# A change to a kernel

A Trainium2 kernel in raw Bass. Each change is traced through the code before it is run; then its result is given, and at the end why.

## The inputs

From the reference program:

~~~python
D_MODEL = 2048
BATCH = 1
SEQ = 256
DEPTH = 1
GRID_W = 64
CTX_LEN = 256
EPS = 1e-6
RWKV_HEADS = 16
RWKV_HEAD = 64
RWKV_DIM = RWKV_HEADS * RWKV_HEAD
DECAY_LORA = 96
AAA_LORA = 96
GATE_LORA = 256
N_DIR = 2
DECAY_SCALE = math.exp(-0.5)
LNX_EPS = 64e-5
MLA_HEADS = 16
Q_LORA = 512
KV_LORA = 512
QK_NOPE = 128
QK_ROPE = 64
V_HEAD = 128
ROPE_THETA = 10000.0
ATTN_SCALE = (QK_NOPE + QK_ROPE) ** -0.5
Q_BLOCK = 128
D_FF = 5632
CONV_W = 3
N_BRANCH = 2
RWKV_IN = 3 * RWKV_DIM + N_DIR * DECAY_LORA + N_DIR * AAA_LORA + GATE_LORA
MLA_IN = Q_LORA + KV_LORA + QK_ROPE
GATE_IN = N_BRANCH * D_MODEL
D_IN = RWKV_IN + MLA_IN + GATE_IN
RWKV_SPLITS = [RWKV_DIM, 2 * RWKV_DIM, 3 * RWKV_DIM,
               3 * RWKV_DIM + N_DIR * DECAY_LORA,
               3 * RWKV_DIM + N_DIR * (DECAY_LORA + AAA_LORA)]
DEPTH_2 = 2
D_POOL = D_MODEL // 2
D_ATTN = D_MODEL // 2
D_MIX = D_POOL + D_ATTN
POOL_WINDOWS = (2, 4, 8, 16)
N_POOL_GROUPS = len(POOL_WINDOWS)
O_POOL_V = 0
def setup_inputs(seed=0):
    out = dict(first_inputs(seed))
    for name, value in second_inputs(seed + 1).items():
        if name != "x":
            out[name + "_2"] = value
    return out
def setup_inputs(seed=0):
    import zlib
    import numpy as np
    out = dict(_drawn_inputs(seed))
    spreads = {}
    factors = {'norm_mix_pre': 4.66,
     'norm_mix_post': 8.0,
     'norm_ffn_pre': 6.715,
     'norm_ffn_post': 8.0,
     'rwkv_k_k': 46.211,
     'rwkv_k_a': 6.018,
     'rwkv_lnx_w': 38.494,
     'rwkv_lnx_b': 37.079,
     'mla_q_norm': 8.0,
     'mla_kv_norm': 8.0,
     'gate_b': 8.0,
     'ffn_conv_b': 8.0,
     'norm_w_2': 4.159,
     'pool_scale_2': 6.495,
     'q_norm_w_2': 8.0,
     'k_norm_w_2': 8.0,
     'lambda_q1_2': 3.711,
     'lambda_k1_2': 23.709,
     'lambda_k2_2': 7.969,
     'subln_w_2': 42.324}
    for name, (base, spread) in spreads.items():
        noise = np.random.default_rng([zlib.crc32(name.encode()), seed]).standard_normal(out[name].shape)
        drawn = base * np.exp(spread * noise) if base else spread * noise
        out[name] = __import__('jax').numpy.asarray(drawn.astype(out[name].dtype))
    for name, factor in factors.items():
        out[name] = (out[name] * factor).astype(out[name].dtype)
    return out
~~~

## The kernel

This version passes the check below. Parts that the changes do not touch are left out, as marked.

~~~python
from contextlib import ExitStack
import numpy as np
import concourse.bass as bass
from concourse import mybir
F32 = mybir.dt.float32
F32R = mybir.dt.float32r
ACT = mybir.ActivationFunctionType
ALU = mybir.AluOpType
AX = mybir.AxisListType
P = 128
D = 2048
DC = D // P
TOK = 256
# ... lines 14 to 30 left out
LA = 3
# ... lines 32 to 34 left out
PHASES = [("ckv", 1, 16, 4, 3), ("kpe", 1, 16, 1, 0), ("cq", 1, 16, 4, 3), ("mla", 8, 8, 7, 7),
          ("kv", 4, 16, 4, 3), ("r", 2, 16, 4, 3), ("lora", 1, 16, 4, 3), ("gl", 1, 16, 2, 1),
          ("rwkv", 8, 0, 0, 0), ("gate", 8, 16, 4, 3), ("rproj", 4, 8, 4, 3), ("mproj", 4, 16, 4, 3),
          ("wout", 4, 16, 4, 3), ("ffn0", 1, 32, 8, 6), ("ffn", 10, 48, 8, 18), ("ffn1", 1, 16, 0, 12)]
# ... lines 39 to 48 left out
C0, B0, D1 = _bases()
# ... lines 50 to 64 left out
CONST = [("ident", 128), ("ones", 128), ("bones", 128), ("bmean", 128), ("sel", 8), ("eps", 2), ("one", 1),
# ... lines 66 to 81 left out
def constants():
# ... lines 83 to 99 left out
    put("one", np.ones((P, 1), np.float32))
# ... lines 101 to 138 left out
def at(labels, label, it=0, base=0):
# ... lines 140 to 142 left out
        self.eng, self.sem, self.n = eng, sem, 0
    def then(self, ins):
        ins.then_inc(self.sem, 1)
        self.n += 1
        self.eng.wait_ge(self.sem, self.n)
def build(nc, A, out):
    ctx = ExitStack()
    with ctx:
        def sem(name):
            return ctx.enter_context(nc.semaphore(name))
# ... lines 153 to 155 left out
        psum = ctx.enter_context(nc.psum_tensor("psum", [P, 8, 512], F32))
        PS = [psum[:, i, :] for i in range(8)]
# ... lines 158 to 175 left out
        spare = sb("spare", [P, 1], 69.625)
# ... lines 177 to 267 left out
        wo = sb("wo", [P, DC, TOK], D0 + 64)
# ... lines 269 to 272 left out
        nsqw = sb("nsqw", [P, 2, 4, TOK], D0 + 105.75)
        nsqy = sb("nsqy", [P, 4, 4, TOK], D0 + 16)
# ... lines 275 to 282 left out
        yffn = sb("yffn", [P, DC, TOK], D0 + 64)
# ... lines 284 to 309 left out
        def C(name, a=0, b=None):
            w = dict(CONST)[name]
            return con[:, COFF[name] + a:COFF[name] + (w if b is None else b)]
# ... lines 313 to 318 left out
        ident, ones, bones, bmean, rot = C("ident"), C("ones"), C("bones"), C("bmean"), C("rot")
        cos, sin = C("cos"), C("sin")
# ... lines 321 to 326 left out
        blk_done = sem("blk_done")
        blk_free = sem("blk_free")
# ... lines 329 to 342 left out
        n_sq = sem("n_sq")
        n_mm = sem("n_mm")
# ... lines 345 to 382 left out
        RW_PE += ["B04", "P10", "w1", "B14", "a0", "X04", "Y04", "tk1", "X14", "Y14", "a1"]
        RW_PE += ["B05", "P11", "kx", "Y05", "B15", "bon", "Y15", "g"]
        RW_PE += ["WU0", "WU1", "GH0", "Q", "GH1", "Z01", "Z11", "al0"] + scan_steps("YZ")[2:]
        RW_ACT = ["v", "ta0", "X01", "Y01", "tb0", "X11", "Y11", "sq", "X02", "Y02", "tk0", "X12", "Y12", "sd", "kn"]
        RW_ACT += ["ta1", "X03", "Y03", "tb1", "w0", "X13", "Y13", "P10", "w1", "a0", "nx", "X04", "Y04", "tk1", "X14", "Y14", "a1", "E0"]
        RW_ACT += ["P11", "Y05", "Y15", "gs", "E1", "WU0", "WU1", "yc", "dc"]
        RW_DVE = ["I1", "B01", "B11", "ar0", "B02", "B12", "ce", "ar1", "B03", "B13", "rc", "out", "L0", "B04", "B14", "L1", "kd"]
        RW_DVE += ["B05", "kk", "B15", "bv", "bt", "abk0", "W0", "W1", "abk1", "GH0", "Q", "GH1"] + scan_steps("I0", "rs")
        LAST_PE, LAST_ACT, LAST_DVE = ["mn", "vr"], ["sd"], ["ce", "out"]
        RW_END = len(FIRST_DVE) + 8 * len(RW_DVE) + len(LAST_DVE)
        SCAN = [[0, 1, 2, 3, 4, 5, 6, 7], [3, 2, 1, 0, 7, 6, 5, 4]]
        s_hi = sem("s_hi")
        s_lo = sem("s_lo")
        mg_done = sem("mg_done")
# ... lines 397 to 402 stand in the diff
        u_hi = sem("u_hi")
        u_lo = sem("u_lo")
        crow_in = sem("crow_in")
        hcon_in = sem("hcon_in")
        rotw_ok = sem("rotw_ok")
        x2_saved = sem("x2_saved")
        x2_in = sem("x2_in")
        pw_in = sem("pw_in")
        lam_pr, lam_mm, lam_e, lam_ok = sem("lam_pr"), sem("lam_mm"), sem("lam_e"), sem("lam_ok")
        xp_zero = sem("xp_zero")
        pl_done = sem("pl_done")
        pw_mm = sem("pw_mm")
        pm_done = sem("pm_done")
        sg_done = sem("sg_done")
# ... lines 417 to 431 left out
        for l in range(2):
# ... lines 433 to 440 left out
            for k in range(32):
                for u in units_at(l, k, 3):
                    AT_PE[l] += [f"PV{u}"]
                    AT_ACT[l] += [f"o{UNITS[l][u][0]}"] if last_of(l, u) else []
                for u in units_at(l, k, 2):
                    AT_PE[l] += [f"T{u}"]
                    AT_ACT[l] += [f"aT{u}"]
                AT_DVE[l] += [f"a{u}" for u in units_at(l, k, 1)]
                for u in units_at(l, k, 0):
                    AT_PE[l] += [f"S{u}"]
                    AT_DVE[l] += [f"mx{u}"]
                    AT_ACT[l] += [f"e{u}"]
            AT_PE[l] += ["no"] + [f"co{h}" for h in range(4)]
# ... lines 454 to 461 stand in the diff
            return buf.rearrange("p (s t) -> p s t", t=TOK) if len(dst.shape) == 3 else buf
        rkv = nc.dram_tensor("rkv", (24, P, T2), F32, kind="Internal").ap()
        o_keep = nc.dram_tensor("o_keep", (P, 16, TOK), F32, kind="Internal").ap()
        cond_keep = nc.dram_tensor("cond_keep", (P, 2, D), F32, kind="Internal").ap()
        x2_keep = nc.dram_tensor("x2_keep", (P, DC, T2), F32, kind="Internal").ap()
        block = ctx.enter_context(nc.Block())
        @block.sync
        def _(sp):
            def seg(view, c0, lc0, nch):
                for r in range(nch // 2):
                    lc = lc0 + 2 * r
                    src = view(r)
                    c = c0 + lc
# ... lines 475 to 513 left out
            for name, w in (("rproj", "w_rwkv_proj"), ("mproj", "w_mla_proj"), ("wout", "w_out")):
# ... lines 515 to 518 left out
            def down(row0, row1, c0, lc0):
                for n in range(4):
                    seg(lambda r: A["w_down"][bass.ds((row0, row1)[r], 256), n * N:n * N + N].rearrange("(a p) n -> p a n", p=P),
                        c0, lc0 + 4 * n, 4)
            seg(cols(A["w_gate"], 0), C0["ffn0"], 0, 16)
            seg(cols(A["w_val"], 0), C0["ffn0"], 16, 16)
            with sp.Fori(0, 10) as it:
# ... lines 526 to 528 left out
                down(r0, r1, c, 16)
                seg(cols(A["w_val"], col), c, 32, 16)
            down(10 * N, 10 * N + 256, C0["ffn1"], 0)
# ... lines 532 to 692 left out
        def _(pe):
# ... lines 694 to 706 left out
            def ada_final(g, cond):
                pe.wait_ge(ada_out, g + 1)
                for m in range(4):
                    mm = pe.matmul(PS[4][:, 256 + 2 * m:258 + 2 * m], ada_sb[:, (m % 2) * P:(m % 2) * P + P],
                                   C("sel", 4 * cond + 2 * (m // 2), 4 * cond + 2 * (m // 2) + 2), start=True, stop=True)
# ... lines 712 to 742 left out
            def total(n, j, of, src, bank=5, squares=None):
                if squares:
                    pe.wait_ge(n_sq, Q0[n] + squares)
                if j == 0:
                    pe.wait_ge(n_std, R0[n])
                pe.matmul(PS[bank][:, 0:src.shape[-1]], ones, src, start=(j == 0), stop=(j == of - 1)).then_inc(n_mm, 1)
# ... lines 749 to 758 left out
            for g in range(5):
                head_group(g)
                head_final(g)
                if g == 1:
                    pe.wait_ge(n_add, DC - 1)
                    total(XT, 0, 1, nacc0[:, :])
# ... lines 765 to 769 left out
            def key_steps(k):
# ... lines 771 to 774 left out
                if 3 <= k < 7:
                    total(CKV, k - 3, 4, nsq1[:, (k - 3) % 2, :], 5, k - 2)
# ... lines 777 to 832 left out
            for it in range(8):
# ... lines 834 to 839 left out
                def key_between(k):
                    for j in range(4 if it == 0 and k == 0 else 0):
                        total(CQ, j, 4, nsq1[:, j % 2, 0:TOK], 5, j + 1)
# ... lines 843 to 874 left out
            def key_norms(done, ready):
                ready()
                for b in range(4):
                    mm = pe.matmul(PS[6][:, 2 * b:2 * b + 2], kk[:, blk(b)], C("hsel"), start=True, stop=True)
# ... lines 879 to 1140 left out
                    pe.wait_ge(rw_act, RW_ACT_END)
                    pe.matmul(PS[7][:, 0:TOK], bmean, yacc[:, :], start=True, stop=True).then_inc(rw_pe, 1)
                if k == 2:
                    pe.wait_ge(rw_dve, at(LAST_DVE, "ce", 0, RW_DVE_END))
                    pe.matmul(PS[7][:, 0:TOK], bmean, fin[:, 1, :], start=True, stop=True).then_inc(rw_pe, 1)
            seg(C0["gate"], 0, 16, B0["gate"], 4, h1, each=gate_free, between=last_norm)
            for it in range(1, 8):
                if it == 1:
                    pe.wait_ge(rw_dve, RW_END)
                    pe.wait_ge(rw_act, RW_ACT_END + 1)
                seg(C0["gate"] + it * 16, 0, 16, B0["gate"] + it * 4, 4, h1_far if it % 2 else h1, back=4)
            for name, n, xh, xl, split in (("rproj", 8, yhi, ylo, (0, 2)), ("mproj", 16, ohi, olo, (4 + 7, 16))):
                for it in range(4):
                    x_ = rows(lambda k: xh[:, k, :], lambda k: xl[:, k, :], TOK, bank=it % 2 * 4)
# ... lines 1155 to 1161 stand in the diff
            out_steps(3)
            for k in range(DC):
                total(X1, k, DC, nsq3[:, k % 2, :], 5, k + 1)
            f1 = rows(lambda k: fhi[:, k, :], lambda k: flo[:, k, :], TOK)
            f1_up = rows(lambda k: fhi[:, k, :], lambda k: flo[:, k, :], TOK, 4)
            ud = [rows(lambda k: uhi[:, k, :], lambda k: ulo[:, k, :], TOK, b) for b in (4, 0)]
            def down(c0, lc0, g, gate_b=None):
                pe.wait_ge(u_lo, g * 4 + 4)
                free = [False, gate_b is not None and (lambda m: pe.wait_ge(blk_free, gate_b + m + 1)),
                        lambda m: pe.wait_ge(dn_free, g * 16 + m + 1), lambda m: pe.wait_ge(dn_free, g * 16 + 4 + m + 1)]
                for n in range(4):
                    seg(c0, lc0 + 4 * n, 4, 0, 4, ud[n % 2], free[n])
            seg(C0["ffn0"], 0, 16, B0["ffn0"], 4, f1, ready=DC + 8)
            seg(C0["ffn0"], 16, 16, B0["ffn0"] + 4, 4, f1_up, False)
            for it in range(10):
                c, b = C0["ffn"] + it * 48, B0["ffn"] + it * 8
                seg(c, 0, 16, b, 4, f1, False, between=lambda k: k == 3 and pe.wait_ge(blk_free, b))
                down(c, 16, it, b)
                seg(c, 32, 16, b + 4, 4, f1_up, lambda m: pe.wait_ge(dn_free, it * 16 + 8 + m + 1),
# ... lines 1181 to 1189 stand in the diff
            for g in range(4):
                context_steps(g)
            for k in range(DC):
                total(X2, k, DC, nsq6[:, k % 2, 0:TOK], 5, 4 + k + 1)
            for l in range(2):
                if l == 1:
                    pe.wait_ge(n_add, DC - 1 + 11)
                    total(X3, 0, 5, nacc6[:, :])
                    for q in range(4):
                        total(X3, q + 1, 5, nsq6[:, q % 2, :], 5, 13 + q)
                hl = h2 if l == 0 else h1
                T = T2 if l == 0 else TOK
                t0 = T2 - T
                if l == 0:
                    pe.wait_ge(dn_free, 176)
# ... lines 1205 to 1318 left out
        def _(act):
            own = Own(act, act_own)
            def hi(c0, lcs, width=N):
                for lc in lcs:
                    c = c0 + lc
                    if lc % 2 == 0:
                        act.wait_ge(raw_in[(lc // 2) % RAW], 2 * c0 + 16 * (lc // 8 + 1))
                    if not isinstance(c, int) or c >= HL:
                        act.wait_ge(w_used, c - HL + 1)
                    act.activation(whi[:, lc % HL, 0:width], raw[:, (lc // 2) % RAW, lc % 2, 0:width], ACT.Copy).then_inc(w_hi, 1)
            def ada_take(g):
                act.wait_ge(ada_used, g * 8 + 8)
                act.activation(ada_sb[:, :], PS[4][:, 0:256], ACT.Copy).then_inc(ada_out, 1)
            def block_done(c_end, d0, m, nblk):
                if m < nblk - 1:
                    act.wait_ge(blk_done, d0 + m + 1)
                else:
                    act.wait_ge(w_used, c_end)
            na, nf, nt = [0], [0], [0]
            def square(n, j, src, dst):
                if j >= 2:
                    act.wait_ge(n_mm, M0[n] + j - 1)
                act.activation(dst, src, ACT.Square).then_inc(n_sq, 1)
            def root(n, dst, bank, width, steps=None):
                act.wait_ge(n_mm, M0[n + 1] if steps is None else M0[n] + steps)
                act.activation(dst, PS[bank][:, 0:dst.shape[-1]], ACT.Sqrt, bias=C("eps", 0, 1), scale=1.0 / width).then_inc(n_std, 1)
            def split(n, T, buf, dst):
                for k in range(n):
                    act.wait_ge(n_f32, nf[0] + 1)
                    act.activation(dst(k), like(buf[:, 1 + na[0] % 2, 0:T], dst(k)), ACT.Copy).then_inc(n_hi, 1)
                    na[0] += 1
                    nf[0] += 1
            def shifted_split(T, buf, shift, dst, after, width=N, then=None):
                for k in range(DC):
# ... lines 1353 to 1365 left out
                    act.activation(dst(k), like(f, dst(k)), ACT.Copy).then_inc(n_hi, 1)
# ... lines 1367 to 1377 left out
            for k in range(DC):
# ... lines 1379 to 1382 left out
                act.activation(nsq0[:, k % 2, :], xT[:, k, :], ACT.Square).then_inc(n_sq, 1)
# ... lines 1384 to 1391 left out
            for m in range(4):
                block_done(c + 16, D1["ckv"], m, 4)
                act.activation(ckv[:, m, :], PS[m][:, :], ACT.Copy).then_inc(blk_free, 1)
# ... lines 1395 to 1398 left out
            act.activation(kpe[:, :], PS[4][:, :], ACT.Copy).then_inc(blk_free, 1)
# ... lines 1400 to 1409 left out
            for m in range(4):
                block_done(c + 16, D1["cq"], m, 4)
                act.activation(cq[:, m, :], PS[m][:, 0:TOK], ACT.Copy).then_inc(blk_free, 1)
# ... lines 1413 to 1421 left out
            def turned(a, u):
                act.wait_ge(mla_pe, at(MLA_PE, f"T{u}", a))
                act.activation((probT, probT2)[u // 2][:, :, (u % 2) * P:(u % 2) * P + P],
                               PS[6][:, :].rearrange("p (k q) -> p k q", q=P), ACT.Copy).then_inc(mla_act, 1)
            for it in range(8):
                c = C0["mla"] + it * 8
                d0 = D1["mla"] + it * 7
# ... lines 1429 to 1441 left out
                for m, dst in enumerate((k_sb[it % 2][:, 0, :], k_sb[it % 2][:, 1, :], v_sb[it % 2][:, 0:2, :], v_sb[it % 2][:, 2:4, :])):
# ... lines 1443 to 1446 left out
                    act.activation(dst, PS[m][:, :], ACT.Copy).then_inc(blk_free, 1)
# ... lines 1448 to 1457 left out
                for m, dst in enumerate((qn[it % 2][:, 0, :], qn[it % 2][:, 1, :], qraw[:, :])):
# ... lines 1459 to 1462 left out
                    act.activation(dst, PS[m][:, 0:TOK], ACT.Copy).then_inc(blk_free, 1)
            def shifted(c, d0, m, nblk, latents=False, end=16, n=None):
                block_done(c + end, d0, m, nblk)
                act.wait_ge(sh_done, n + 1 - (m if nblk == 4 else 2 + m))
                if latents:
                    act.activation(pad[:, m, 1, 1:TOK + 1], PS[m][:, 0:TOK], ACT.Copy).then_inc(blk_free, 1)
                else:
                    act.activation(pad[:, m, :, 1:TOK + 1], PS[m][:, :].rearrange("p (s t) -> p s t", t=TOK), ACT.Copy).then_inc(blk_free, 1)
            for it in range(4):
# ... lines 1472 to 1493 left out
                for m in range(4):
                    shifted(c, D1["kv"] + it * 3, m, 4, n=it * 4 + m)
            for it in range(2):
                c = C0["r"] + it * 16
                hi(c, range(LA, 16 + LA))
                for m in range(4):
                    shifted(c, D1["r"] + it * 3, m, 4, True, n=it * 4 + 16 + m)
# ... lines 1501 to 1503 left out
            for m in range(4):
                shifted(c, D1["lora"], m, 4, n=24 + m)
# ... lines 1506 to 1513 left out
            for m in range(2):
                block_done(c + 16, D1["gl"], m, 2)
                act.activation(pad_g[:, m, 1:TOK + 1], PS[m][:, 0:TOK], ACT.Copy).then_inc(blk_free, 1)
            def key_squares(done, p):
                act.wait_ge(rw_in, p * 80 + 80)
                done(act.activation(kk[:, :], k_t[:, :], ACT.Square, scale=pv[:, 4:5]), "sq")
            def key_root(done, pe_at):
                pe_at("kn")
                done(act.activation(knrm[:, :], PS[6][:, 0:8], ACT.Sqrt), "kn")
            def key_spread(done, dve_at):
                dve_at("rc")
                done(act.activation(kn_tok[:, :, :].rearrange("p b (h c) -> p (b h) c", c=CH), knrm[:, :].unsqueeze(2).to_broadcast([P, 8, CH]), ACT.Copy), "nx")
# ... lines 1526 to 1555 left out
            for it in range(8):
# ... lines 1557 to 1565 left out
                def a_turned(d):
                    pe_at(f"ta{d}")
                    done(act.activation(atok_r[d][:, :, :, 0:64].rearrange("p h b c -> p b h c"), PS[7][:, :].rearrange("p (b h c) -> p b h c", h=2, c=64), ACT.Copy), f"ta{d}")
                def turned(label, dst):
                    pe_at("trv" if label == "v" else label)
                    done(act.activation(dst[:, :, :], b4(7), ACT.Copy), label)
                def x_out(d, l):
                    pe_at(f"X{d}{l}")
                    done(act.activation(xinv[d][:, :, :], g8(2 * d), ACT.Copy), f"X{d}{l}")
                def y_out(d, l):
                    pe_at(f"Y{d}{l}")
                    done(act.activation(yinv[d][:, :, :], g8(2 * d + 1), ACT.Copy), f"Y{d}{l}")
                def values_out(d):
                    pe_at(f"P1{d}")
                    done(act.activation(atok_r[d][:, :, :, 64:P], PS[7][:, :].rearrange("p (h b c) -> p h b c", h=2, c=64), ACT.Copy), f"P1{d}")
                def solved(d):
                    pe_at(f"WU{d}")
                    done(act.activation(wu[d][:, 0, :, :], b4(2 * d), ACT.Copy), f"WU{d}")
# ... lines 1584 to 1597 left out
                done(act.activation(yacc[:, :], PS[7][:, 0:TOK], ACT.Sqrt, bias=C("eps", 1, 2)), "sd")
# ... lines 1599 to 1623 left out
                done(act.activation(gsb[:, :], PS[5][:, 0:TOK], ACT.Copy), "gs")
# ... lines 1625 to 1629 left out
                done(act.activation(yacc[:, :].rearrange("p (b e c) -> p b e c", e=2, c=CH), psum[:, 2:4, 0:P].rearrange("p e (b c) -> p b e c", c=CH), ACT.Copy), "yc")
                dve_at("Z16")
                chunk_decays(done)
            def split_hi(src, dst, g, n=4):
                act.activation(dst[:, n * g:n * g + n, :], src[:, n * g:n * g + n, :], ACT.Copy).then_inc(s_hi, 1)
            for half, dst in enumerate((g_rwkv, g_mla)):
                for it in range(4):
                    c, d0 = C0["gate"] + half * 64 + it * 16, D1["gate"] + half * 12 + it * 3
                    if half == 0 and it == 0:
                        hi(c, (3, 4, 5, 6))
                        act.wait_ge(rw_pe, at(LAST_PE, "vr", 0, 8 * len(RW_PE) + len(FIRST_PE)))
                        act.activation(yacc[:, :], PS[7][:, 0:TOK], ACT.Sqrt, bias=C("eps", 1, 2)).then_inc(rw_act, 1)
# ... lines 1642 to 1649 left out
                    for m in range(4):
                        block_done(c + 16, d0, m, 4)
# ... lines 1652 to 1665 left out
            def out_squares(g):
                act.wait_ge(blk_free, B0["wout"] + 4 * g + 4)
                if g >= 2:
                    act.wait_ge(n_mm, M0[WO] + 4 * g - 4)
                act.activation(nsqw[:, g % 2, :, :], wo[:, 4 * g:4 * g + 4, :], ACT.Square).then_inc(n_sq, 1)
            for it in range(4):
                c = C0["wout"] + it * 16
                if it == 0:
                    hi(c, range(LA, 6))
                    act.wait_ge(mg_done, 4)
                    split_hi(mrg, mhi, 3)
                    hi(c, range(6, 8))
                    act.wait_ge(s_lo, 4 + 8 + 4)
                else:
                    hi(c, range(LA, 8))
# ... lines 1681 to 1690 stand in the diff
                square(X1, k, x1[:, k, :], nsq3[:, k % 2, :])
            root(X1, nrs3[:, :], 5, D)
            shifted_split(TOK, nap3, lambda k, j: mod1[:, 48 + k, j:j + 1], lambda k: fhi[:, k, :], C0["ffn0"])
            def gate_out(c_end, d0):
                for m in range(4):
                    block_done(c_end, d0, m, 4)
                    act.activation(gpad[:, m, 1:TOK + 1], PS[m][:, 0:TOK], ACT.Copy).then_inc(blk_free, 1)
            def gelu(g, c):
                hi(c, range(16 + LA, 20 + LA))
                for m in range(4):
                    act.wait_ge(cv_done, g * 4 + m + 1)
                    act.activation(ge[:, m, :], ge[:, m, :], ACT.Gelu_apprx_tanh, bias=Vd("conv_b", g * 4 + m)).then_inc(ge_done, 1)
                    hi(c, range(20 + 2 * m + LA, 22 + 2 * m + LA))
            def u_split(b):
                for m in range(4):
                    act.wait_ge(blk_free, b + m + 1)
                    act.activation(uhi[:, m, :], ge[:, m, :], ACT.Copy).then_inc(u_hi, 1)
            c, d0 = C0["ffn0"], D1["ffn0"]
# ... lines 1709 to 1713 left out
            u_split(B0["ffn0"] + 4)
            for it in range(10):
                c, d0 = C0["ffn"] + it * 48, D1["ffn"] + it * 18
                hi(c, range(LA, 16 + LA))
                gate_out(c + 16, d0)
                gelu(it + 1, c)
                hi(c, range(28 + LA, 48 + LA))
                u_split(B0["ffn"] + it * 8 + 4)
            def down_squares(g):
                act.wait_ge(dn_free, 160 + 4 * g + 4)
                act.activation(nsqy[:, g, :, :], yffn[:, 4 * g:4 * g + 4, :], ACT.Square).then_inc(n_sq, 1)
            def context_squares(g):
                if g >= 2:
# ... lines 1727 to 1736 stand in the diff
                context_squares(g)
            for k in range(DC):
                act.wait_ge(x1_done, DC + k + 1)
                if k >= 2:
                    act.wait_ge(n_mm, M0[X2] + 16 + k - 1)
                act.activation(nsq6[:, k % 2, 0:TOK], xall[:, k, TOK:T2], ACT.Square).then_inc(n_sq, 1)
                if k == 7:
                    root(X2, nrs6[:, 0:TOK], 4, D, 16)
            def out_square(q):
                act.wait_ge(blk_free, B0["out0"] + q + 1)
                if q >= 14:
                    act.wait_ge(n_mm, M0[X3] + q - 12)
                elif q >= 2:
                    act.wait_ge(n_add, A0[X3] + max(1, q - 2))
                act.activation(nsq6[:, q % 2, :], xall[:, q, :], ACT.Square).then_inc(n_sq, 1)
            for l in range(2):
# ... lines 1753 to 1762 left out
                for it in range(2):
                    c = C0[f"poolv{l}"] + it * 16
                    hi(c, range(LA if it else LA + 14, 16 + LA))
                    for m in range(4):
                        block_done(c + 16, D1[f"poolv{l}"] + 3 * it, m, 4)
                        if it:
                            act.wait_ge(pl_done, 8 * l + m + 1)
                        if l == 0:
                            act.activation(xp[:, m, :, 16:16 + TOK], PS[m][:, :].rearrange("p (s t) -> p s t", t=TOK), ACT.Copy).then_inc(blk_free, 1)
                        else:
                            act.activation(xp[:, m, 1, 16:16 + TOK], PS[m][:, 0:TOK], ACT.Copy).then_inc(blk_free, 1)
                def done(ins):
                    ins.then_inc(at_act[l], 1)
                def heads(it):
                    c, d0, b = C0[f"qkv{'ab'[it]}{l}"], D1[f"qkv{'ab'[it]}{l}"], B0[f"qkv{'ab'[it]}{l}"]
                    def squares(ns):
                        for n in ns:
# ... lines 1780 to 1783 left out
                            done(act.activation(sq2[:, n % 4, ts], qk[:, n, ts], ACT.Square))
                    for i in range(3):
# ... lines 1786 to 1789 left out
                        else:
# ... lines 1791 to 1799 left out
                            done(act.activation(rs2[:, :], PS[5][:, :], ACT.Sqrt, bias=C("eps", 0, 1), scale=1.0 / 64))
                            hi(c, range(48, 48 + LA))
                        for m in range(4):
                            block_done(c + 16 * i + 16, d0 + 3 * i, m, 4)
                            ts = slice(t0 if i == 0 else 0, T2)
                            dst = qk[:, 4 * i + m, ts] if i < 2 else v2[:, m, :]
                            act.activation(dst, PS[m][:, 0:dst.shape[1]], ACT.Copy).then_inc(blk_free, 1)
# ... lines 1807 to 1809 left out
                def turned(it, k):
                    for u in units_at(l, k, 3):
                        if last_of(l, u):
                            h = units[u][0]
                            act.wait_ge(at_pe[l], at(AT_PE[l], f"PV{u}", it))
                            act.activation(mix[:, it * 4 + 8 + h, t0:T2], PS[7][:, t0:T2], ACT.Copy)
                            done(act.activation(qk[:, h, t0:T2], PS[7][:, t0:T2], ACT.Square))
                    for u in units_at(l, k, 2):
                        nk = 2 if units[u][1] < 2 else 4
                        act.wait_ge(at_pe[l], at(AT_PE[l], f"T{u}", it))
                        done(act.activation(aTs[:, u % 2, 0:nk, :], PS[6][:, 0:nk * P].rearrange("p (k q) -> p k q", q=P), ACT.Copy))
                def attention(it, k):
# ... lines 1822 to 1831 left out
                    if k == SUMS_AT[l]:
                        act.wait_ge(at_pe[l], at(AT_PE[l], "no", it))
                        done(act.activation(rs2[:, t0:T2], PS[4][:, t0:T2], ACT.Sqrt, bias=C("eps", 0, 1), scale=1.0 / P))
                def gates(name, it):
                    for k in range(32):
# ... lines 1837 to 1841 left out
                        if it == 1 and k == 31:
                            act.wait_ge(at_dve[l], 2 * len(AT_DVE[l]))
                            act.activation(mixhi0[:, :, t0:T2], mix[:, 0:2, t0:T2], ACT.Copy).then_inc(s_hi, 1)
                        for m in range(4 if k % 16 == 15 else 0):
                            n = 16 * l + 8 * it + 4 * j + m
                            block_done(c + 16, D1[f"{name}{l}"] + 3 * j, m, 4)
# ... lines 1848 to 1864 left out
                if l == 0:
# ... lines 1866 to 1871 left out
                    act.activation(spare[:, :], C("one"), ACT.Sqrt)
# ... lines 1873 to 1879 left out
        def _(dve):
            own = Own(dve, dve_own)
            def lo(c0, lcs, width=N):
                for lc in lcs:
                    dve.wait_ge(w_hi, c0 + lc + 1)
                    dve.tensor_tensor(wlo[:, lc % HL, 0:width], raw[:, (lc // 2) % RAW, lc % 2, 0:width],
                                      whi[:, lc % HL, 0:width].bitcast(F32), ALU.subtract).then_inc(w_lo, 1)
            def reduced(n, cond, junk, acc=None):
# ... lines 1888 to 1893 left out
                dve.tensor_tensor_reduce(junk[:, n % 2, :], red_raw[m % 2][:, :], cond[:, j, m % 2 * HALF:m % 2 * HALF + HALF], 1.0,
                                         acc if m % 2 else V("b_ada_2", b), ALU.mult, ALU.add, acc).then_inc(red_done, 1)
            def ada_bias(g, mod, bias, n):
                dve.wait_ge(ada_fin, g + 1)
                dve.tensor_tensor(mod[:, bass.ds(n, 4), :], PS[4][:, 256:264].rearrange("p (m j) -> p m j", j=2),
                                  Vd(bias, n, 4).unsqueeze(2).to_broadcast([P, 4, 2]), ALU.add).then_inc(mod_ready, 1)
# ... lines 1900 to 1903 left out
            def add_square(n, q, sq, acc):
                dve.wait_ge(n_sq, Q0[n] + q + 1)
                if q >= 2:
                    dve.wait_ge(n_add, A0[n] + q - 1)
                dve.tensor_tensor(acc, sq[:, 0, :] if q == 1 else acc, sq[:, q % 2, :], ALU.add).then_inc(n_add, 1)
# ... lines 1909 to 1945 left out
            dve.tensor_scalar(mu_keep[:, :], V("mu", 0, 30), -1.0, 1.0, ALU.mult, ALU.add)
# ... lines 1947 to 1955 left out
            own.then(dve.scalar_tensor_tensor(gain[:, :, :], mod1[:, 16:32, :], 1.0, V("mix_pre", 0, 16).unsqueeze(2).to_broadcast([P, 16, 2]),
                                              ALU.add, ALU.mult))
# ... lines 1958 to 1970 left out
            for i in range(LA, 16):
                lo(c, (i,))
                if i == 6:
# ... lines 1974 to 1976 left out
                    own.then(dve.tensor_tensor(kpe[:, TOK:T2], ropet[:, 0, :], ropet[:, 1, :], ALU.add))
# ... lines 1978 to 1985 left out
            def query(a):
# ... lines 1987 to 1989 left out
                dve.tensor_tensor(qpad[a % 2][0:64, 0, :], ropet[0:64, 0, :], ropet[0:64, 1, :], ALU.add)
                dve.tensor_tensor(qpad[a % 2][64:P, 1, :], ropet[64:P, 0, :], ropet[64:P, 1, :], ALU.add).then_inc(mla_dve, 1)
# ... lines 1992 to 2032 left out
            def shift(m, mu, n, dst, latents=False, src=None):
# ... lines 2034 to 2036 left out
                own.then(dve.tensor_tensor(sh_a[:, s, :], src[:, :, 0:TOK], src[:, :, 2:TOK + 2], ALU.add))
                own.then(dve.tensor_scalar(sh_a[:, s, :], sh_a[:, s, :], mu_half[:, bass.ds(mu, 1)], None, ALU.mult))
                dve.scalar_tensor_tensor(dst, src[:, :, 1:TOK + 1], mu_keep[:, bass.ds(mu, 1)], sh_a[:, s, :], ALU.mult, ALU.add).then_inc(sh_done, 1)
# ... lines 2040 to 2096 left out
            m64 = lambda i: C("masks", i * CH, i * CH + CH)
            mask8 = lambda i: m64(i).unsqueeze(1).to_broadcast([P, 8, CH])
            mask4 = lambda i: m64(i).unsqueeze(1).unsqueeze(1).to_broadcast([P, 2, 4, CH])
            eye8 = C("eye64").unsqueeze(1).to_broadcast([P, 8, CH])
            TT, TS, STT = dve.tensor_tensor, dve.tensor_scalar, dve.scalar_tensor_tensor
# ... lines 2102 to 2104 left out
            def sums(done, d, act_at):
                in3, ex3 = [x[d][:, :].rearrange("p (c t) -> p c t", t=CH) for x in (l_in, l_ex)]
                act_at(f"w{d}")
                own.then(dve.tensor_tensor_scan(l_in[d][:, :], C("restart"), sig[:, d, :], 0.0, ALU.mult, ALU.add))
                own.then(TS(tot[d][:, :], in3[:, :, CH - 1], 1.0, None, ALU.mult))
                if d == 0:
                    done(TT(l_ex[d][:, :], l_in[d][:, :], sig[:, d, :], ALU.subtract), f"L{d}")
                else:
                    own.then(TT(ex3, tot[d][:, :].unsqueeze(2).to_broadcast([P, 8, CH]), in3, ALU.subtract))
                    done(TT(l_in[d][:, :], l_ex[d][:, :], sig[:, d, :], ALU.add), f"L{d}")
            def key_inverse(done, act_at):
                act_at("kn")
                own.then(TS(knrm[:, :], knrm[:, :], 1e-12, None, ALU.max))
                done(dve.reciprocal(knrm[:, :], knrm[:, :]), "rc")
            def key_directions(done, act_at):
                for d in range(2):
                    act_at(f"a{d}")
                    own.then(TS(kdir[d][:, :], icl[d][:, :], 1.0, pv[:, 5:6], ALU.subtract, ALU.mult))
                    t = STT(kdir[d][:, :], kdir[d][:, :], 1.0, k_t[:, :], ALU.add, ALU.mult)
# ... lines 2124 to 2129 left out
            def bonus_keys(done):
                own.then(TT(bonus[:, :], kdir[0][:, TOK:T2], kdir[1][:, TOK:T2], ALU.add))
                own.then(TT(bonus[:, :], bonus[:, :], r_t[:, :], ALU.mult))
                done(TS(bonus[:, :], bonus[:, :], pv[:, 6:7], 0.5, ALU.mult, ALU.mult), "bt")
# ... lines 2134 to 2146 left out
            def normed(done, act_at, slot):
# ... lines 2148 to 2150 left out
                own.then(TS(fin[:, 0, :], fin[:, 0, :], pv2[:, 0:1], pv2[:, 1:2], ALU.mult, ALU.add))
                own.then(TT(fin[:, 0, :], fin[:, 0, :], bv[:, :], ALU.add))
                done(TT(y_all[:, bass.ds(slot, 1), :], fin[:, 0, :].unsqueeze(1), gsb[:, :].unsqueeze(1), ALU.mult), "out")
            two = lambda bank, c0, n=256: psum[:, bank:bank + 2, c0:c0 + n].rearrange("p h (b c) -> p h b c", c=CH)
            def inverse_step(then, d, i):
# ... lines 2156 to 2159 left out
                elif i == 2:
                    then(TT(aT[d][:, :, :], aT[d][:, :, :], eye8, ALU.add))
                elif i == 3:
                    then(TT(xinv[d][:, :, :], xinv[d][:, :, :], eye8, ALU.add))
# ... lines 2164 to 2190 left out
            for it in range(8):
# ... lines 2192 to 2211 left out
                def solved(d):
                    pe_at(f"WU{d}")
                    done(TS(wu[d][:, 1, :, :], PS[2 * d + 1][:, :].rearrange("p (b c) -> p b c", c=P), 1.0, None, ALU.mult), f"W{d}")
                def chunk_steps(d):
                    pe_at(f"GH{d}")
                    own.then(TT(be(g1t[d]), eb(5, 0), C("eye64").unsqueeze(1).unsqueeze(1).to_broadcast([P, 4, 2, CH]), ALU.add))
                    done(TT(be(hd[d]), eb(5, 256), dec[d][:, :].rearrange("p (b e) -> p b e", e=2).unsqueeze(3).to_broadcast([P, 4, 2, CH]), ALU.mult), f"GH{d}")
                def chunk_queries():
                    pe_at("Q")
                    for d in range(2):
                        t = TT(bec(qt[d]), eb(0, d * P, P), bec(r_s[d]), ALU.add)
# ... lines 2223 to 2225 left out
                def state(d, i):
                    c = SCAN[d][i]
                    pe_at(f"Z{d}{i}")
                    done(STT(zs[d][:, i + 1, :], PS[(7, 5)[d]][:, (i % 2) * CH:(i % 2) * CH + CH], dec[d][:, c:c + 1], hd[d][:, c, :], ALU.mult, ALU.add), f"Z{d}{i}")
# ... lines 2230 to 2281 left out
            TT, TS, STT = dve.tensor_tensor, dve.tensor_scalar, dve.scalar_tensor_tensor
# ... lines 2283 to 2288 left out
            def block_done(c_end, d0, m, nblk):
                if m < nblk - 1:
                    dve.wait_ge(blk_done, d0 + m + 1)
                else:
                    dve.wait_ge(w_used, c_end)
# ... lines 2294 to 2304 left out
            for it in range(4):
# ... lines 2306 to 2311 left out
                for m in range(4):
                    block_done(c + 8, D1["rproj"] + it * 3, m, 4)
# ... lines 2314 to 2316 left out
            for it in range(4):
# ... lines 2318 to 2321 left out
                lo(c, range(8, 16 + LA))
                for m in range(4):
                    block_done(c + 16, D1["mproj"] + it * 3, m, 4)
                    n = bass.ds(it * 4 + m, 1)
                    TT(g_mla[:, n, :], PS[it % 2 * 4 + m][:, 0:TOK].unsqueeze(1), g_mla[:, n, :], ALU.mult).then_inc(blk_free, 1)
                    dve.wait_ge(blk_free, B0["mproj"] + it * 4 + m + 1)
                    t = TT(mrg[:, n, :], mrg[:, n, :], g_mla[:, n, :], ALU.add)
                    if m < 3:
                        own.then(t)
                t.then_inc(mg_done, 1)
            lo(C0["wout"], (3, 4, 5))
            split_lo(mrg, mhi, mlo, 3)
            dve.wait_ge(s_lo, ns[0])
# ... lines 2335 to 2340 stand in the diff
                norm_scale(n, nrs3[:, :])
                if ready:
                    ready()
                for k in range(DC):
                    if k % 4 == 0:
                        own.then(TT(src[:, k:k + 4, :], src[:, k:k + 4, :], rs[:, 0:TOK].unsqueeze(1).to_broadcast([P, 4, TOK]), ALU.mult))
                    STT(dst(k), src[:, k, :], cf[:, k:k + 1], x1[:, k, :], ALU.mult, ALU.add).then_inc(x1_done, 1)
            def gains(mod, s, g, n=DC):
                own.then(STT(gain[:, :, :], mod[:, s:s + DC, :], 1.0, g.unsqueeze(2).to_broadcast([P, DC, 2]), ALU.add, ALU.mult))
            dve.wait_ge(mod_ready, ADA_HEAD + 24)
            residual(WO, lambda k: x1[:, k, :], wo, 32, "mix_post", lambda: dve.wait_ge(x1_in, 16))
            gains(mod1, 64, V("ffn_pre", 0, 16))
            norm_scale(X1, nrs3[:, :])
            modulated(TOK, lambda k: x1[:, k, :], nap3, nrs3, lambda k: fhi[:, k, :], lambda k: flo[:, k, :], C0["ffn0"])
            def conv(b, g, c, before_last=None):
                for m in range(4):
# ... lines 2357 to 2361 left out
                    own.then(TS(ge[:, m, :], gpad[:, m, 0:TOK], w(0), None, ALU.mult))
                    own.then(STT(ge[:, m, :], gpad[:, m, 1:TOK + 1], w(1), ge[:, m, :], ALU.mult, ALU.add))
                    STT(ge[:, m, :], gpad[:, m, 2:TOK + 2], w(2), ge[:, m, :], ALU.mult, ALU.add).then_inc(cv_done, 1)
            def gated(c_end, d0, g):
                for m in range(4):
                    block_done(c_end, d0, m, 4)
# ... lines 2368 to 2372 left out
            def add_up(c0, lc0, d0, n):
                for m in range(4):
                    block_done(c0 + lc0 + 4 * n + 4, d0 + 3 * n, m, 4)
                    k = 4 * n + m
                    TT(yffn[:, k, :], yffn[:, k, :], PS[(n + 1) % 2 * 4 + m][:, 0:TOK], ALU.add).then_inc(dn_free, 1)
            def down(c0, lc0, d0, first):
                for n in range(first, 4):
                    if n != 1 or first == 0:
                        lo(c0, range(lc0 + 4 * n + LA, lc0 + 4 * n + 4 + LA))
                    add_up(c0, lc0, d0, n)
            own.then(dve.memset(yffn[:, :, :], 0.0))
            dve.memset(gpad[:, :, :], 0.0).then_inc(ff_zero, 1)
            c, d0 = C0["ffn0"], D1["ffn0"]
            lo(c, range(LA + 14, 16 + LA))
            conv(B0["ffn0"], 0, c)
            lo(c, range(24 + LA, 32 + LA))
            gated(c + 32, d0 + 3, 0)
            def lo_ffn(c, lc0, n):
                for i in range(4):
                    lo(c, range(lc0 + 4 * i + LA, lc0 + 4 * i + 4 + LA))
                    for _ in range((i + 1) * n // 3 - i * n // 3 if i < 3 else 0):
                        reduced(lo_reduced.n, cond_l, junk_l)
                        lo_reduced.n += 1
            for it in range(10):
                c, d0 = C0["ffn"] + it * 48, D1["ffn"] + it * 18
                lo_ffn(c, 0, RED_FFN[it] // 2)
                conv(B0["ffn"] + it * 8, it + 1, c, lambda: add_up(c, 16, d0 + 3, 0))
                down(c, 16, d0 + 3, 1)
# ... lines 2401 to 2407 stand in the diff
            for l in range(2):
                gains(mod2, 48 * l + 16, V("norm_2", 16 * l, 16))
                if l == 0:
                    norm_scale(X2, nrs6[:, 0:TOK])
                    norm_scale(X2, nrs6[:, TOK:T2], 2)
                else:
                    norm_scale(X3, nrs6[:, :])
                modulated(T2, lambda k: xall[:, k, :], nap6, nrs6, lambda k: hhi[:, :, k, :], lambda k: hlo[:, :, k, :], C0[f"poolv{l}"])
                if l == 0:
                    own.then(TT(lam[:, 0:4].rearrange("p (a b) -> p a b", b=1), V("lambda", 0, 8).rearrange("p (a b) -> p a b", b=2)[:, :, 0:1],
                                V("lambda", 0, 8).rearrange("p (a b) -> p a b", b=2)[:, :, 1:2], ALU.mult))
                    for i in range(2):
                        t = TS(sub2[:, i:i + 1], V("subln", i), 1.0 - LAM_INIT[i], None, ALU.mult)
# ... lines 2421 to 2431 left out
                def window(it, m):
# ... lines 2433 to 2436 left out
                    own.then(TT(sw[:, 0, sq_, 1:L], x_[:, :, 0:L - 1], x_[:, :, 1:L], ALU.add))
                    a, cur = 1, 0
                    for j in range(g):
                        s = 1 << j
                        own.then(TT(sw[:, 1 - cur, sq_, a + s:L - a - s], sw[:, cur, sq_, a:L - a - 2 * s], sw[:, cur, sq_, a + 2 * s:L - a], ALU.add))
                        a, cur = a + s, 1 - cur
                    inv_ = C("invcnt", g * TOK, g * TOK + TOK).unsqueeze(1).to_broadcast([P, T // TOK, TOK])
# ... lines 2444 to 2448 left out
                def pooled(it, g):
                    dve.wait_ge(pw_mm, 4 * l + it * 2 + g + 1)
                    for j in range(2):
                        k = it * 4 + g * 2 + j
                        TS(mix[:, k, t0:T2], PS[5 + j][:, 0:T], V("pool_scale", 8 * l + k), None, ALU.mult).then_inc(pm_done, 1)
# ... lines 2454 to 2461 left out
                def heads(it):
                    c = C0[f"qkv{'ab'[it]}{l}"]
                    def ropes(bs):
                        for b in bs:
# ... lines 2466 to 2470 left out
                            done(TT(qk[:, b, TOK:T2], rope2[:, 0, :], rope2[:, 1, :], ALU.add), f"t{b}", it)
# ... lines 2472 to 2475 left out
                    if it == 0:
                        for i in range(2):
                            t = TS(rotw[:, i, :], rot, V(("qn_2", "kn_2")[i], l), None, ALU.mult)
# ... lines 2479 to 2482 left out
                    if l == 0 and it == 0:
                        dve.wait_ge(lam_e, 1)
                        for i in range(2):
                            own.then(TT(lam[:, 4 + i:5 + i], lam[:, 2 * i:2 * i + 1], lam[:, 2 * i + 1:2 * i + 2], ALU.subtract))
                            own.then(TS(lam[:, 4 + i:5 + i], lam[:, 4 + i:5 + i], LAM_INIT[i], None, ALU.add))
# ... lines 2488 to 2496 left out
                def attention(it, k):
# ... lines 2498 to 2508 left out
                    for u in units_at(l, k, 1):
# ... lines 2510 to 2514 left out
                        own.then(TS(pr[:, i, 1, 0:nk], pr[:, i, 1, 0:nk], smx2[:, s + 7:s + 8], None, ALU.mult))
                        done(STT(pr[:, i, 0, 0:nk], pr[:, i, 0, 0:nk], smx2[:, s + 6:s + 7], pr[:, i, 1, 0:nk], ALU.mult, ALU.subtract), f"a{u}", it)
                    for u in units_at(l, k, 0):
# ... lines 2518 to 2521 left out
                        done(TS(smx2[:, s + 2:s + 4], smx2[:, s:s + 2], -DIFF_SCALE, None, ALU.mult), f"mx{u}", it)
# ... lines 2523 to 2559 left out
                def out_add(it, ahead):
# ... lines 2561 to 2571 left out
                    for m in range(4):
                        block_done(c + 16, D1[f"out{l}"] + it * 3, m, 4)
                        n = bass.ds(it * 4 + m, 1)
                        gate = lambda j: mod2[:, bass.ds(it * 4 + 48 * l + 32 + m, 1), j:j + 1].rearrange("p a b -> p (a b)")
                        if l == 0:
                            own.then(STT(xall[:, n, 0:TOK], PS[m][:, 0:TOK].unsqueeze(1), gate(1), xall[:, n, 0:TOK], ALU.mult, ALU.add))
                        STT(xall[:, n, TOK:T2], PS[m][:, T - TOK:T].unsqueeze(1), gate(0), xall[:, n, TOK:T2], ALU.mult, ALU.add).then_inc(blk_free, 1)
# ... lines 2579 to 2636 left out
~~~

## The check

Each version is built for the chip and then run in the instruction-level simulator with its race detector on. The run must end, and the outputs must be finite and agree with the reference within bounds. A version can fail by a data race, a semaphore race, a deadlock, NaN or inf, wrong values, a read of memory that it has not written, or a refusal by the build. The simulator fills memory that was never written with NaN and refuses most reads of bytes that still belong to an earlier tile.

## Change 1, to the kernel above

~~~diff
--- before.py
+++ after.py
@@ -397,6 +397,7 @@
         x1_in = sem("x1_in")
         x1_done = sem("x1_done")
         dn_free = sem("dn_free")
+        yf_add = sem("yf_add")
         ff_zero = sem("ff_zero")
         cv_done = sem("cv_done")
         ge_done = sem("ge_done")
@@ -454,8 +455,8 @@
             AT_ACT[l] += ["rto"]
             AT_DVE[l] += ["rco"] + [f"fo{h}" for h in range(4)]
         XT, CKV, CQ, WO, X1, YF, X2, X3 = range(8)
-        Q0 = [0, 16, 20, 24, 28, 44, 48, 68, 84]
-        M0 = [0, 1, 5, 9, 25, 41, 57, 89, 94]
+        Q0 = [0, 16, 20, 24, 31, 47, 54, 74, 90]
+        M0 = [0, 1, 5, 9, 25, 41, 48, 80, 85]
         R0 = [0, 1, 2, 3, 4, 5, 6, 8]
         A0 = [0, 0, 0, 0, 0, 0, 0, 15]
         def like(buf, dst):
@@ -1155,7 +1156,7 @@
                     seg(C0[name] + it * n, 0, n, B0[name] + it * 4, 4, x_, parts=split, back=4)
             def out_steps(g):
                 for m in range(4):
-                    total(WO, 4 * g + m, DC, nsqw[:, g % 2, m, :], 5, g + 1)
+                    total(WO, 4 * g + m, DC, nsqw[:, g % 2, m, :], 5, g + 1 if g < 3 else 4 + m)
             for it in range(4):
                 seg(C0["wout"] + it * 16, 0, 16, B0["wout"] + it * 4, 4, rows(lambda k: mhi[:, k, :], lambda k: mlo[:, k, :], TOK), parts=(4 + 8, 4),
                     between=lambda k: k == 12 and it > 0 and out_steps(it - 1))
@@ -1181,9 +1182,11 @@
                     between=lambda k: k == 3 and pe.wait_ge(dn_free, it * 16 + 16))
             down(C0["ffn1"], 0, 10)
             pe.wait_ge(dn_free, 160 + 12)
-            for g in range(4):
-                for m in range(4):
-                    total(YF, 4 * g + m, DC, nsqy[:, g, m, :], 5, g + 1)
+            for g in range(3):
+                pe.wait_ge(yf_add, g + 1)
+                total(YF, g, 7, nsqy[:, g, 0, :])
+            for m in range(4):
+                total(YF, 3 + m, 7, nsqy[:, 3, m, :], 5, 4 + m)
             def context_steps(g):
                 for m in range(4):
                     total(X2, 4 * g + m, DC, nsqc[:, g % 2, m, :], 4, g + 1)
@@ -1681,10 +1684,14 @@
                     out_squares(it - 1)
                 hi(c, range(8, 16 + LA))
                 for m in range(4):
+                    if it == 3 and m == 0:
+                        act.wait_ge(n_mm, M0[WO] + 8)
                     block_done(c + 16, D1["wout"] + it * 3, m, 4)
-                    act.activation(wo[:, 4 * it + m, :], PS[m][:, 0:TOK], ACT.Copy).then_inc(blk_free, 1)
+                    if it < 3:
+                        act.activation(wo[:, 4 * it + m, :], PS[m][:, 0:TOK], ACT.Copy).then_inc(blk_free, 1)
+                    else:
+                        act.activation(nsqw[:, 1, m, :], PS[m][:, 0:TOK], ACT.Square).then_inc(n_sq, 1)
             act.activation(spare[:, :], C("one"), ACT.Sqrt)
-            out_squares(3)
             root(WO, nrs3[:, :], 5, D)
             for k in range(DC):
                 act.wait_ge(x1_done, k + 1)
@@ -1727,10 +1734,14 @@
                     act.wait_ge(n_mm, M0[X2] + 4 * g - 4)
                 act.activation(nsqc[:, g % 2, :, :], xall[:, 4 * g:4 * g + 4, 0:TOK], ACT.Square).then_inc(n_sq, 1)
             for n in range(4):
-                hi(C0["ffn1"], range(4 * n + LA, 4 * n + 4 + LA))
+                hi(C0["ffn1"], range(4 * n + LA, 4 * n + 2 + LA))
                 if n:
                     down_squares(n - 1)
-            down_squares(3)
+                hi(C0["ffn1"], range(4 * n + 2 + LA, 4 * n + 4 + LA))
+            act.activation(spare[:, :], C("one"), ACT.Sqrt)
+            for m in range(4):
+                act.wait_ge(dn_free, 160 + 12 + m + 1)
+                act.activation(nsqy[:, 3, m, :], yffn[:, 12 + m, :], ACT.Square).then_inc(n_sq, 1)
             root(YF, nrs3[:, :], 5, D)
             act.wait_ge(crow_in, 16)
             for g in range(4):
@@ -2335,6 +2346,10 @@
             for it in range(4):
                 lo_reduced(C0["wout"] + it * 16, cond_l, junk_l, RED_WOUT, 0 if it else 3)
             assert lo_reduced.n == RED_MID
+            for m in range(4):
+                block_done(C0["wout"] + 64, D1["wout"] + 9, m, 4)
+                TS(wo[:, 12 + m, :], PS[m][:, 0:TOK], 1.0, None, ALU.mult).then_inc(blk_free, 1)
+            dve.wait_ge(blk_free, B0["wout"] + 16)
             def residual(n, dst, src, g0, post, ready):
                 own.then(TT(cf[:, :], mod1[:, g0:g0 + 16, 0], V(post, 0, 16), ALU.mult))
                 rs = nrs3
@@ -2401,7 +2416,14 @@
                 dve.wait_ge(dn_free, it * 16 + 16)
                 lo_ffn(c, 32, RED_FFN[it] - RED_FFN[it] // 2)
                 gated(c + 48, d0 + 15, it + 1)
-            down(C0["ffn1"], 0, D1["ffn1"], 0)
+            for n in range(4):
+                lo(C0["ffn1"], range(4 * n + LA, 4 * n + 2 + LA))
+                if n:
+                    dve.wait_ge(n_sq, Q0[YF] + n)
+                    own.then(TT(nsqy[:, n - 1, 0:2, :], nsqy[:, n - 1, 0:2, :], nsqy[:, n - 1, 2:4, :], ALU.add))
+                    TT(nsqy[:, n - 1, 0, :], nsqy[:, n - 1, 0, :], nsqy[:, n - 1, 1, :], ALU.add).then_inc(yf_add, 1)
+                lo(C0["ffn1"], range(4 * n + 2 + LA, 4 * n + 4 + LA))
+                add_up(C0["ffn1"], 0, D1["ffn1"], n)
             dve.wait_ge(dn_free, 176)
             residual(YF, lambda k: xall[:, k, TOK:T2], yffn, 80, "ffn_post", None)
             dve.wait_ge(red_done, RED_ALL)
~~~

### Trace

1. Hunks in order.
- New semaphore `yf_add`.
- `Q0` and `M0` are renumbered from X1 on.
- PE `out_steps`: group 3 waits on `4 + m` squares.
- PE YF sums: 7 matmuls in bank 5 instead of 16, three of them behind `yf_add`.
- ACT `wout`, it 3: squares go from `PS[m]` straight into `nsqw[:, 1, m, :]`. The copies to `wo` and their `blk_free` increments leave ACT, and so does `out_squares(3)`.
- ACT `ffn1`: `hi` ranges are halved around `down_squares`, an extra Sqrt goes into `spare`, and group 3 is squared per m.
- DVE `wout` tail: `TS(wo[:, 12 + m, :], PS[m]...)` increments `blk_free`, followed by a wait for B0["wout"] + 16.
- DVE `ffn1`: `lo` is halved, and pair sums in `nsqy` increment `yf_add`.

2. Do the constants match the counts? WO now has 3 group squares plus 4 single ones, which is 7, so X1 starts at 24 + 7 = 31. X1 has 16, giving YF 47. YF has 3 + 4 = 7, giving X2 54; X2 has 4 + 16 = 20, giving X3 74, and 16 more end at 90. For `M0`, WO and X1 keep 16 each (9, 25, 41), YF has 7 (48), X2 32 (80) and X3 5 (85). All agree.

3. WO totals on PE. For g = 0, 1, 2 the waits are n_sq 25, 26, 27. For g = 3, `Q0[n] + squares` is 28, 29, 30, 31, exactly the single squares. `start` falls at j 0 and `stop` at j 15. `root(WO)` waits for n_mm 25, as many as are issued.

4. Can ACT overwrite `nsqw[:, 1]` before PE has read group 1? Matmuls 4 to 7 read it and bring n_mm to 9 + 8 = 17. `act.wait_ge(n_mm, M0[WO] + 8)` is that number. PE issues `out_steps(1)` inside the it 2 segment, so the wait is reachable before it 3 blocks finish.

5. `blk_free` now has two incrementers within wout. ACT gives 12 for it 0 to 2 and DVE the last 4. Could a DVE increment stand in for a late ACT one? `out_steps(2)` runs at k == 12 of the it 3 segment and waits for n_sq 27. That comes from `out_squares(2)`, which first waits for blk_free B0["wout"] + 12. The blocks finish after that point, although the body of `seg` is left out. So ACT's 12 precede DVE's first, and `dve.wait_ge(blk_free, B0["wout"] + 16)` needs all 16. It also covers DVE's read of ACT's `wo` chunks and of its own.

6. Reuse of banks 0 to 3 by ffn0: DVE's reads are released through `blk_free`. ACT's Square reads have no such increment, but PE's `out_steps(3)` waits for n_sq 31, after all four, before any ffn0 matmul. Closed by that wait.

7. Who orders the two readers of `PS[m]` in it 3? ACT: `block_done(c + 16, D1["wout"] + it * 3, m, 4)`, then `act.activation(nsqw[:, 1, m, :], PS[m][:, 0:TOK], ACT.Square)`. DVE: `block_done(C0["wout"] + 64, D1["wout"] + 9, m, 4)`, then `TS(wo[:, 12 + m, :], PS[m][:, 0:TOK], 1.0, ...)`. With it = 3 these are the same waits: blk_done D1 + 10, D1 + 11, D1 + 12, then w_used C0 + 64. Each engine reads 256 fp32 columns on 128 partitions of the same bank, m = 0 to 3.

8. Is one held behind the other by another wait? ACT's extra wait is n_mm 17, given by PE well earlier, and not by DVE. DVE waits on nothing from ACT's squares: n_sq is not waited on there. ACT does not wait for the DVE `blk_free` increments either. Both have finished their weight work (`hi` to 16 + LA; the printed `lo_reduced` call covers the same chunk) and can wake on the same PE increment. So the reads overlap with nothing between them.

9. Does a pair of reads matter? The Trainium skill's PSUM page says that ScalarE-read with VectorE-read in one bank × quadrant raises `PSUM_COLLISION` in every measured execute. It says that colliding readers mostly get wrong data, and that the hardware neither arbitrates nor stalls. All four quadrants are shared here. The old code had only ACT read these banks, then square from SBUF after `blk_free`. The solver shows the contrary habit: `wu[d][:, 0]` is taken by ACT from bank 2d while DVE takes `PS[2 * d + 1]`. This stands as an unordered bank conflict.

10. YF on DVE. For n = 1, the wait is n_sq 48, given by `down_squares(0)`, which waits for dn_free 164 from `add_up` of n = 0. For n = 3 it is n_sq 50 and dn_free 172. The first add makes slots 0 and 1 from 0 + 2 and 1 + 3 and is followed by `own.then`; the second adds slots 0 and 1 and raises `yf_add`. The sum is complete. All operands are fp32 SBUF.

11. Deadlock in `ffn1`? ACT does `hi` 4n+3, 4n+4, then `down_squares(n - 1)`, then 4n+5, 4n+6. DVE's first `lo` pair needs only ACT's first pair; its second pair follows the n_sq wait that ACT satisfies earlier. `add_up(n)` needs chunks to 4n+3, already split, so PE can finish. No cycle. n = 3 ends at 18, as before.

12. PE's YF sums use bank 5. `ud[0]` with n = 2 used banks 4 to 7, and `pe.wait_ge(dn_free, 160 + 12)` releases them. The n = 3 blocks are in banks 0 to 3, so DVE's last adds and PE's sums do not share a bank. Single squares wait for n_sq 51 + m, that is 47 + 4 + m, from ACT after dn_free 173 + m. `root(YF)` waits for n_mm 48, equal to the 41 + 7 issued.

13. `spare` gets a harmless Sqrt of the constant one. `nsqw` and `nsqy` keep their size and place, and the new `wo` writes by DVE fall after PE has finished wout.

14. Weighing: the counts, handshakes and sums close. What remains is step 7: ACT and DVE read the same bank under the same wait four times, with no edge between them. The remaining doubt is whether the check counts two reads as a conflict; the documented hardware rule does. The forecast is a race through a PSUM bank conflict at the wout tail.

Verdict before the run: it fails with a data race (chance of passing: 37 in 100).

### Result

The version failed with a data race.

~~~text
PsumBankConflict: PSUM bank conflict (core 0): DVE READ(psum) and the earlier Activation READ(psum) both use PSUM bank 0, partitions 0-31, and nothing orders them: the earlier instruction is Activation instruction #1269 and engine DVE is only synchronized with Activation instructions through #1268.
Prior Instruction I-36869 : ACT Activation wait:S[blk_done]>=142 out=[dt.float32@nsqw_194_set+1024:[[2048, 128], [1, 256]]] in=[dt.float32@psum_set:[[4096, 128], [1, 256]], 0, 1, 0] func=ActivationFunctionType.Square  update:S[n_sq]++1
Current Instruction I-45016 : DVE TensorScalarPtr wait:S[blk_done]>=142 out=[dt.float32@wo_189_set+3072:[[4096, 128], [1, 256]]] in=[dt.float32@psum_set:[[4096, 128], [1, 256]], 1] op0=AluOpType.mult reverse0=False op1=AluOpType.bypass reverse1=False apply_transpose=False is_tensor_scalar_addr=False is_scalar_tensor_tensor=False is_tensor_tensor_scan=False negate_second_output=False  update:S[blk_free]++1
~~~

## Trying a fix

Step 7 found it: in the message, ACT #1269 and the DVE instruction both wait blk_done 142 and read bank 0, the m = 0 case. DVE must wait for that m's ACT square, n_sq Q0[WO] + 4 + m, because groups 0 to 2 raised three.

~~~diff
--- before.py
+++ after.py
@@ -2349,4 +2349,5 @@
             for m in range(4):
                 block_done(C0["wout"] + 64, D1["wout"] + 9, m, 4)
+                dve.wait_ge(n_sq, Q0[WO] + 4 + m)
                 TS(wo[:, 12 + m, :], PS[m][:, 0:TOK], 1.0, None, ALU.mult).then_inc(blk_free, 1)
             dve.wait_ge(blk_free, B0["wout"] + 16)
~~~

The waits become 28 to 31, so each DVE read follows the completed ACT square of the same bank. ACT needs only n_mm 17 and the finished blocks there, never DVE's copies, so no cycle appears. Later n_sq increments come from ACT after the counted ones. No total changes. The remaining risk is a second fault in the ffn1 tail or in left-out lines; the printed counts there close. Chance of passing: 88 in 100.

The patched version passed the check.

The pass confirms that four `n_sq` waits are enough to order the DVE copies behind the ACT squares in the simulator; the patched version was not run on a chip. It cures the fault and keeps the change. What it gives up is the overlap of square m with copy m in one bank; square m + 1 may still run beside copy m. The kept `block_done` is now redundant, since ACT's square waits for the same event.

## Why change 1 failed

The deciding rule is that ScalarE and VectorE may not use one PSUM bank and quadrant unordered, reads included; it rests on the check's message and the Trainium skill's PSUM page. Before the change ACT alone read these banks, and DVE took the data from `wo`.

A chip would be harmed when the reads overlap: colliding readers mostly get wrong data.

The trace in hindsight. The forecast was right, by the real cause. Steps 7 and 8 decided it.

Step 13 is false: "the new `wo` writes by DVE fall after PE has finished wout". In the failing version the wait for m = 0 to 2 is only `blk_done` at D1 + 10 to D1 + 12; only m = 3 waits for `w_used`. No harm follows, because PE does not read `wo`.

Step 1 is also wrong about `M0`: "`Q0` and `M0` are renumbered from X1 on" holds for `Q0` only. `M0` keeps 25 for X1 and 41 for YF, and first changes at X2, from 57 to 48. Step 2 counts it rightly, so nothing else rests on the slip.

Step 5 leaned on the left-out body of `seg`, and step 8 on the left-out definition of `lo_reduced`.

The result settles step 14's doubt: the check does count two reads of one bank as a conflict. The patched version's pass supports the renumbered counts and the `yf_add` handshake in the simulator, though no run tested them alone.

To carry over. When a change lets a second engine read a PSUM bank in a quadrant that another engine may be reading at that time, check for a wait that puts one read behind the other's completion; reading only does not make it safe.
